# A change to a kernel

A Trainium2 kernel in raw Bass. Each change is traced through the code before it is run; then its result is given, and at the end why.

## The inputs

From the reference program:

~~~python
D_MODEL = 2048
BATCH = 1
SEQ = 256
DEPTH = 1
DEC_BATCH = 8
DEC_SEQ = 1
PAST_LEN = 2048
PAGE_SIZE = 128
D_MIX = D_MODEL
D_HGRN = D_MIX // 2
HGRN_DK = 128
HGRN_DV = 128
HGRN_HEADS = D_HGRN // HGRN_DV
D_FORGET = HGRN_HEADS * HGRN_DK
D_POOL = D_MIX - D_HGRN
POOL_WINDOWS = (2, 4, 8, 16)
N_POOL = len(POOL_WINDOWS)
D_PG = D_POOL // N_POOL
POOL_BUF = max(POOL_WINDOWS) - 1
D_IN = 2 * D_FORGET + 2 * D_HGRN + D_POOL
D_FF = -(-(8 * D_MODEL) // (3 * 256)) * 256
PLE_DIM = 256
CHUNK = 16
EPS = 1e-6
kernel_name = "hymba_hgrn2_multiscale_pool_decoder"
_drawn_inputs = setup_inputs
def setup_inputs(seed: int = 0) -> dict:
    key = jax.random.key(seed)
    ks = jax.random.split(key, 20)
    f32 = jnp.float32
    def nrm(k, shape, scale):
        return jax.random.normal(k, shape, f32) * scale
    def gain(k, shape):
        return 1.0 + 0.02 * jax.random.normal(k, shape, f32)
    return {
        'x_prompt': nrm(ks[0], (BATCH, SEQ, D_MODEL), 1.0),
        'x_sample': nrm(ks[1], (DEC_BATCH, DEC_SEQ, D_MODEL), 1.0),
        'state_hgrn': nrm(ks[2], (DEPTH, DEC_BATCH, HGRN_HEADS, HGRN_DK, HGRN_DV), 0.5),
        'state_pool': nrm(ks[3], (DEPTH, DEC_BATCH, POOL_BUF, D_POOL), 1.0),
        'p_prompt': nrm(ks[4], (DEPTH, BATCH, SEQ, PLE_DIM), 1.0),
        'p_sample': nrm(ks[5], (DEPTH, DEC_BATCH, DEC_SEQ, PLE_DIM), 1.0),
        'g_mix': gain(ks[6], (DEPTH, D_MODEL)),
        'w_in': nrm(ks[7], (DEPTH, D_MODEL, D_IN), D_MODEL ** -0.5),
        'lb_logits': nrm(ks[8], (DEPTH, D_FORGET), 0.5),
        'g_head': gain(ks[9], (DEPTH, HGRN_DV)),
        'w_pool': nrm(ks[10], (DEPTH, N_POOL, D_PG, D_PG), D_PG ** -0.5),
        'pool_scale': gain(ks[11], (DEPTH, D_POOL)),
        'w_out': nrm(ks[12], (DEPTH, D_MIX, D_MODEL), D_MIX ** -0.5),
        'g_ffn': gain(ks[13], (DEPTH, D_MODEL)),
        'w_gate_up': nrm(ks[14], (DEPTH, D_MODEL, 2 * D_FF), D_MODEL ** -0.5),
        'w_down': nrm(ks[15], (DEPTH, D_FF, D_MODEL), D_FF ** -0.5),
        'w_ple': nrm(ks[16], (DEPTH, PLE_DIM, D_MODEL), PLE_DIM ** -0.5),
        'g_ple': gain(ks[17], (DEPTH, D_MODEL)),
        'w_ple_gate': nrm(ks[18], (DEPTH, D_MODEL, D_MODEL), D_MODEL ** -0.5),
        'g_final': gain(ks[19], (D_MODEL,)),
    }
def setup_inputs(seed=0):
    import zlib
    import numpy as np
    out = dict(_drawn_inputs(seed))
    spreads = {}
    factors = {'g_head': 7.106, 'pool_scale': 5.444, 'g_ffn': 4.746, 'g_ple': 7.438, 'g_final': 2.91}
    for name, (base, spread) in spreads.items():
        noise = np.random.default_rng([zlib.crc32(name.encode()), seed]).standard_normal(out[name].shape)
        drawn = base * np.exp(spread * noise) if base else spread * noise
        out[name] = __import__('jax').numpy.asarray(drawn.astype(out[name].dtype))
    for name, factor in factors.items():
        out[name] = (out[name] * factor).astype(out[name].dtype)
    return out
~~~

## The kernel

This version passes the check below. Parts that the changes do not touch are left out, as marked.

~~~python
from contextlib import ExitStack
import numpy as np
import concourse.bass as bass
from concourse import mybir
ALU = mybir.AluOpType
ACT = mybir.ActivationFunctionType
F32 = mybir.dt.float32
F16 = mybir.dt.float16
U8 = mybir.dt.uint8
P = 128
D = 2048
KT = D // P
SEQ = 256
NSAMP = 8
TOK = SEQ + NSAMP
HEADS = 8
# ... lines 17 to 24 left out
EPS = 1e-6
LEVELS = 8
COLS = 512
BLOCK_KT = 2
TPG = COLS // P
RAW_SLOTS = 4
HL_SLOTS = 8
AHEAD = 4
WSCALE = 1024.0
NSCALE = 8.0
HSCALE = 0.25
C_N = 1.0 / (WSCALE * NSCALE)
# ... lines 37 to 39 left out
QSCALE = DK ** -0.5
# ... lines 41 to 46 left out
NVEC = sum(n for _, n in VEC_ROWS)
# ... lines 48 to 91 left out
S_IN = Stage(None, 10, 8)
OUT_GROUPS = D // COLS
S_OUT_O, S_OUT_P = [], []
for _ in range(OUT_GROUPS):
    S_OUT_O.append(Stage(S_OUT_O[-1] if S_OUT_O else S_IN, 1, 4))
S_POOL = Stage(S_OUT_O[-1], 1, 2, closed=True)
for _ in range(OUT_GROUPS):
# ... lines 99 to 107 left out
IN_KIND = ("q", "f", "v", "q", "f", "v", "g", "g", "u", "u")
IN_HALF = (0, 0, 0, 1, 1, 1, 0, 1, 0, 1)
IN_GATED = (0, 1, 3, 4, 6, 7)
IN_BLOCKS = S_IN.b_end
QUAD_AT = (17, 41)
SAMPLE_AT = (26, 38, 50, 58)
BUF_AT, U_LAST_AT, OSS_AT = 44, (73, 81), 70
RMS_AT, ROOT_AT, SAMPLE_ROOT_AT = 64, 65, 71
# ... lines 116 to 122 stand in the diff
MIX_BLOCKS += [(st, 0, j) for st in S_OUT_P for j in range(4)]
# ... lines 124 to 135 stand in the diff
        _r = _b - QUAD_AT[_c]
        if _r == 0:
            JOBS += [(f"dg_{_c}_{a}", "dve") for a in range(2)]
        elif _r in range(2, 16, 2):
            JOBS += [(f"lv_{_c}_{_r // 2 - 1}", "dve")]
        elif _r in (9, 11):
            JOBS += [(f"vt_{2 * _c + (_r - 9) // 2}", "act")]
# ... lines 143 to 160 left out
    if _b in U_LAST_AT:
# ... lines 162 to 164 left out
    if _b in O_MIX_AT:
# ... lines 166 to 168 left out
Y_AT = (4, 5, 6)
# ... lines 170 to 172 left out
Y_LAST, Y_CUT = (KT - 1) * P, (KT - 1) * P // 2
JOB = {name: n for n, (name, _) in enumerate(JOBS)}
JOB_BANKS = 4
MASKS = P + (LEVELS - 1) * (P // 2)
# ... lines 177 to 180 left out
def drain_of(name):
    return JOBS[JOB[name]][1], drained_value(JOB[name])
def build(nc, io):
    with ExitStack() as ctx:
        def sb(name, shape, dt=F32):
            return ctx.enter_context(nc.sbuf_tensor(name, shape, dt))
        def sem(name):
            return ctx.enter_context(nc.semaphore(name))
        raw = sb("raw", [P, RAW_SLOTS, BLOCK_KT * COLS])
        hi = sb("hi", [P, HL_SLOTS, BLOCK_KT * COLS], F16)
        lo = sb("lo", [P, HL_SLOTS, BLOCK_KT * COLS], F16)
        nrm = sb("nrm", [P, KT * TOK])
        mix = sb("mix", [P, KT * TOK])
        xe = sb("xe", [P, 3 * D])
        big = sb("big", [P, 6 * HEADS * TOK])
        hid = sb("hid", [P, KT * TOK])
        n_hi = nrm[:, 0:KT * TOK // 2].bitcast(F16).rearrange("p (k t) -> p k t", t=TOK)
        n_lo = nrm[:, KT * TOK // 2:].bitcast(F16).rearrange("p (k t) -> p k t", t=TOK)
        m_hi = mix[:, 0:KT * TOK // 2].bitcast(F16).rearrange("p (k t) -> p k t", t=TOK)
        m_lo = mix[:, KT * TOK // 2:].bitcast(F16).rearrange("p (k t) -> p k t", t=TOK)
        x_tok = xe[:, 0:2 * D].rearrange("p (a d) -> p a d", a=2)
        x_smp = xe[0:NSAMP, 2 * D:3 * D]
        e_all = xe[:, 0:KT * TOK].rearrange("p (k t) -> p k t", t=TOK)
        h_all = hid[:, :].rearrange("p (k t) -> p k t", t=TOK)
        def part(n):
            return big[:, n * HEADS * TOK:(n + 1) * HEADS * TOK].rearrange("p (h t) -> p h t", t=TOK)
        q_all, f_all, k_all, v_all, sg_all, u_all = (part(n) for n in range(6))
        pd_all = u_all
        FFW = FT * TOK // 2
# ... lines 210 to 216 stand in the diff
        junk = big[:, 4 * D:5 * D]
        masks_f = big[:, 5 * D:5 * D + MASKS]
        e_sq, e_ssq = mix[:, 0:TOK], mix[:, TOK:2 * TOK]
        y_tok = big[:, 0:2 * D].rearrange("p (a d) -> p a d", a=2)
        y_smp = big[0:NSAMP, 2 * D:3 * D]
        pd_hi = big[:, 0:HEADS * TOK // 2].bitcast(F16).rearrange("p (k t) -> p k t", t=TOK)
        pd_lo = big[:, HEADS * TOK // 2:HEADS * TOK].bitcast(F16).rearrange("p (k t) -> p k t", t=TOK)
        scores = mix[:, 0:1536].rearrange("p (a h t) -> p a h t", a=3, h=4)
# ... lines 225 to 240 left out
        gate_t = sb("gate_t", [P, TPG, TOK])
        a32 = sb("a32", [P, 2, TOK])
        tg32 = sb("tg32", [P, 2, TOK])
        ident = sb("ident", [P, P])
        ones = sb("ones", [P, P])
        ident16 = sb("ident16", [P, P], F16)
        masks = sb("masks", [P, MASKS], U8)
        rcnt = sb("rcnt", [P, 4, 16])
        win_sel = sb("win_sel", [NSAMP * POOL_BUF, 4, NSAMP])
        vec = sb("vec", [P, NVEC])
        gm8 = sb("gm8", [P, KT])
        gf8 = sb("gf8", [P, KT])
        gh8 = sb("gh8", [P, 1])
        ps8 = sb("ps8", [P, 8])
        lbt = sb("lbt", [P, 4, 8])
        nomlb = sb("nomlb", [P, 8])
        ss = sb("ss", [P, 3])
        rs = sb("rs", [P, 3])
        rt = sb("rt", [P, HEADS * 2])
        ss_o = sb("ss_o", [P, HEADS, 2])
        rs_o = sb("rs_o", [P, HEADS, 2])
        o_smp = sb("o_smp", [P, HEADS, NSAMP])
        o_sq = sb("o_sq", [P, HEADS, NSAMP])
        o_ms = sb("o_ms", [P, HEADS, NSAMP])
        pt_hi = sb("pt_hi", [P, 2, TOK], F16)
        pt_lo = sb("pt_lo", [P, 2, TOK], F16)
# ... lines 267 to 272 stand in the diff
        hi_done, lo_done, used = sem("hi_done"), sem("lo_done"), sem("used")
        acc_done, acc_free = sem("acc_done"), sem("acc_free")
        gate_ready = sem("gate_ready")
        job_done = sem("job_done")
        drained = {"act": sem("drained_act"), "dve": sem("drained_dve")}
        x_in = [sem("x_in0"), sem("x_in1"), sem("x_in_smp")]
        id_in, c_in, v_in, p_in, buf_in = sem("id_in"), sem("c_in"), sem("v_in"), sem("p_in"), sem("buf_in")
# ... lines 280 to 286 stand in the diff
        lev_ready, tot_ready, zero_ready = sem("lev_ready"), sem("tot_ready"), sem("zero_ready")
        sf_out = sem("sf_out")
        pool_ready, pd_hi_ready, pd_ready = sem("pool_ready"), sem("pd_hi_ready"), sem("pd_ready")
        mix_tmp, mix_hi, mix_ready = sem("mix_tmp"), sem("mix_hi"), sem("mix_ready")
        chain = sem("chain")
        esum_ready, hsq_ready, diag_ready = sem("esum_ready"), sem("hsq_ready"), sem("diag_ready")
        out_chain, ffn_chain, down_chain, gate_chain = (sem(n) for n in ("out_chain", "ffn_chain", "down_chain", "gate_chain"))
        e_rstd, e_ready, osq_ready, kv4_ready, xn_bc, rs_final = sem("e_rstd"), sem("e_ready"), sem("osq_ready"), sem("kv4_ready"), sem("xn_bc"), sem("rs_final")
        y_scaled_dve, y_scaled_act = sem("y_scaled_dve"), sem("y_scaled_act")
        rs0_ready, xn_act = sem("rs0_ready"), sem("xn_act")
        ff_ready, hg_ready, xn_o = sem("ff_ready"), sem("hg_ready"), sem("xn_o")
# ... lines 298 to 300 left out
        def y_bank(eng, name):
            eng.wait_ge(job_done, job_value(name))
# ... lines 303 to 315 left out
        def _(sp):
# ... lines 317 to 376 left out
        def _(pool):
# ... lines 378 to 380 left out
            for name, n in VEC_ROWS:
                at = VEC_AT[name][0]
                src = io[name].rearrange("a (k p) -> (a k) p", p=P) if name != "g_final" else \
# ... lines 384 to 419 left out
        def _(act):
            def split(st, i, j):
                act.wait_ge(landed[st.raw_slot(j)], 16 * st.landed(i, j))
                b = st.block(i, j)
                if not (isinstance(b, int) and b < HL_SLOTS):
                    act.wait_ge(used, b - st.hl_before(i, j) + 1)
                nc.scalar.activation(hi[:, st.hl_slot(j), :], raw[:, st.raw_slot(j), :], ACT.Copy,
                                     scale=WSCALE).then_inc(hi_done, 1)
            def gates(st, i, ns, c, j=0, reuse=False):
                for n in ns:
# ... lines 430 to 432 left out
                    nc.scalar.activation(gate_t[:, n, :], acc[:, n, 0:TOK], ACT.Sigmoid, scale=c).then_inc(gate_ready, 1)
            def group(st, i, evac, nxt=None, between=None):
                for j in range(AHEAD, st.bpg):
                    split(st, i, j)
                    if between and j == AHEAD + 1:
                        between()
                if nxt is None:
                    for j in range(AHEAD):
                        split(st, i + 1, j)
                else:
                    for j in range(min(AHEAD, nxt.bpg)):
                        split(nxt, 0, j)
# ... lines 445 to 472 stand in the diff
                    return
                dst = v_all if IN_KIND[i] == "v" else u_all
                for n in range(TPG):
                    wait_tile(act, S_IN, i, n)
                    nc.scalar.activation(dst[:, TPG * IN_HALF[i] + n, :], acc[:, n, 0:TOK], ACT.Copy, scale=C_N)\
                        .then_inc(acc_free, 1)
            def quad_part(c, r):
                if r in (9, 11):
                    name = f"vt_{2 * c + (r - 9) // 2}"
                    wait_job(name)
                    nc.scalar.activation(v_tok[:, r - 9:r - 7], wrk[:, JOB[name] % JOB_BANKS, :]
                                         .rearrange("p (h a v) -> p h a v", h=2, a=2), ACT.Copy).then_inc(drained["act"], 1)
                elif r == 16:
                    wait_job(f"cr_{c}")
                    nc.scalar.activation(scores[:, 2], wrk[:, JOB[f"cr_{c}"] % JOB_BANKS, :]
                                         .rearrange("p (h t) -> p h t", h=4), ACT.Copy).then_inc(drained["act"], 1)
                elif r in (18, 19):
                    name = f"ks_{2 * c + r - 18}"
                    wait_job(name)
                    nc.scalar.activation(k_end_tok[:, 2 * r - 36:2 * r - 34], wrk[:, JOB[name] % JOB_BANKS, :]
                                         .rearrange("p (h a v) -> p h a v", h=2, a=2), ACT.Copy).then_inc(drained["act"], 1)
                elif r in (20, 21):
# ... lines 495 to 499 left out
                    for h in range(2):
                        for a in range(2):
                            nc.scalar.activation((a32, tg32)[h][:, a, 0:P], o_ps[:, h, a, :], ACT.Square,
                                                 accum_out=ss_o[:, 2 * p + h, a:a + 1])
# ... lines 504 to 527 left out
            def x_tile(k):
                wait_job(f"xt_{k}")
                nc.scalar.activation(h_all[:, k, 0:SEQ], wrk[:, JOB[f"xt_{k}"] % JOB_BANKS, 0:SEQ], ACT.Copy)\
                    .then_inc(drained["act"], 1)
# ... lines 532 to 541 left out
            def square_h(i):
                for n in range(TPG):
                    act.wait_ge(acc_free, S_OUT_P[i].tile(0, n) + 1)
                    act.wait_ge(out_chain, i * TPG + (n + 1))
                    nc.scalar.activation(gate_t[:, n, :], h_all[:, i * TPG + n, :], ACT.Square).then_inc(hsq_ready, 1)
            for b in range(MIX_END):
                st, i, j = MIX_BLOCKS[b]
                if st is S_IN and j == 7:
                    evict_in(i)
                if st is S_POOL:
# ... lines 552 to 562 stand in the diff
                for c in range(QUADS):
                    quad_part(c, b - QUAD_AT[c])
                for p in range(PAIRS):
                    sample_part(p, b - SAMPLE_AT[p])
                if b in U_LAST_AT:
                    n = U_LAST_AT.index(b)
                    wait_job(f"ut_{n}")
                    nc.scalar.activation(u_last[:, n * 512:(n + 1) * 512],
                                         wrk[0:POOL_BUF + NSAMP, JOB[f"ut_{n}"] % JOB_BANKS, :], ACT.Copy)\
                        .then_inc(drained["act"], 1)
                if b == PD_HI_AT:
                    act.wait_ge(pool_ready, len(WINDOWS))
                    act.wait_ge(pd_ready, 1)
                    nc.scalar.activation(pd_hi, pd_all, ACT.Copy, scale=NSCALE).then_inc(pd_hi_ready, 1)
                if b == ROOT_AT:
                    act.wait_ge(mean_ready, 2)
                    nc.scalar.activation(rs_o[:], rs_o[:], ACT.Sqrt).then_inc(rstd_ready, 1)
                if b == SAMPLE_ROOT_AT:
                    act.wait_ge(mean_ready, 3)
                    nc.scalar.activation(o_sq[:], o_sq[:], ACT.Sqrt).then_inc(rstd_ready, 1)
# ... lines 583 to 587 left out
            for j in range(4):
                split(S_FFN, 0, j)
                for n in range(TPG):
                    wait_tile(act, S_PLE, 0, n, j)
                    nc.scalar.activation(e_all[:, TPG * j + n, :], acc[:, n, 0:TOK], ACT.Copy, scale=C_N)\
                        .then_inc(acc_free, 1)
                if j == 0:
                    act.wait_ge(mean_ready, 4)
                    nc.scalar.activation(rs[:], rs[:], ACT.Sqrt).then_inc(rstd_ready, 1)
                for k in ((), range(0, 2), range(2, 6), range(6, KT))[j]:
                    act.wait_ge(xn_ready, 2 + k + 1)
                    nc.scalar.activation(n_hi[:, k, :], ntmp(k), ACT.Copy).then_inc(n_hi_ready, 1)
            with act.Fori(0, S_FFN.groups - 1) as i:
                group(S_FFN, i, lambda: gates(S_FFN, i, range(2), C_FFN))
            group(S_FFN, S_FFN.groups - 1, lambda: gates(S_FFN, S_FFN.groups - 1, range(2), C_FFN), S_DOWN)
            act.wait_ge(mean_ready, 5)
            nc.scalar.activation(rstd_bc, rstd_bc, ACT.Sqrt).then_inc(rstd_ready, 1)
            with act.Fori(0, S_DOWN.groups - 1) as i:
                group(S_DOWN, i, lambda: None)
            group(S_DOWN, S_DOWN.groups - 1, lambda: None, S_GATE)
            act.wait_ge(e_ready, KT)
# ... lines 609 to 612 left out
            def y_taken(c):
                nc.scalar.activation(y_tok[:, 1, y_cols(c)], y_bank(act, f"yp_{c}_1")[:, 0:len(Y_GROUPS[c]) * P], ACT.Copy)\
                    .then_inc(drained["act"], 1)
# ... lines 616 to 629 left out
            for n, cols in enumerate((slice(0, Y_CUT), slice(Y_CUT, Y_LAST))):
# ... lines 631 to 636 left out
                if n == 1:
                    act.wait_ge(drained["act"], drain_of("yl_1")[1])
                    cols = slice(Y_CUT, D)
                act.dma_start(io["y_prompt"][0, P:SEQ, cols], y_tok[:, 1, cols]).then_inc(stored, 16)
        @block.vector
        def _(dve):
            links = [0]
            stt, ts, tt = nc.vector.scalar_tensor_tensor, nc.vector.tensor_scalar, nc.vector.tensor_tensor
            def link(ins):
                if isinstance(ins, str):
                    dve.wait_ge(drained["dve"], drain_of(ins)[1])
                    return
                links[0] += 1
                ins.then_inc(chain, 1)
                dve.wait_ge(chain, links[0])
            def split(st, i, j):
                dve.wait_ge(hi_done, st.block(i, j) + 1)
                stt(lo[:, st.hl_slot(j), :], raw[:, st.raw_slot(j), :], WSCALE, hi[:, st.hl_slot(j), :],
                    ALU.mult, ALU.subtract).then_inc(lo_done, 1)
# ... lines 656 to 664 left out
            def wait_job(name):
                dve.wait_ge(job_done, job_value(name))
            def newton(r, v, tmp):
                link(stt(tmp, r, -0.5, r, ALU.mult, ALU.mult))
                link(tt(tmp, tmp, v, ALU.mult))
                return stt(r, tmp, 1.5, r, ALU.add, ALU.mult)
            def token_rstd(name, n):
                ts(ss[:, 0:2], bank(name)[:, 0:2], 1.0 / D, EPS, ALU.mult, ALU.add)
                link(drain(ts(ss[0:NSAMP, 2:3], bank(name)[0:NSAMP, 2:3], 1.0 / D, EPS, ALU.mult, ALU.add), name))
                nc.vector.reciprocal(rs[:], ss[:]).then_inc(mean_ready, 1)
                dve.wait_ge(rstd_ready, n)
                return newton(rs[:], ss[:], rt[:, 0:3])
            def rstd_row(name, n):
                link(drain(ts(h_sq, bank(name)[:, 0:TOK], 1.0 / D, EPS, ALU.mult, ALU.add), name))
                nc.vector.reciprocal(rstd_bc, h_sq).then_inc(mean_ready, 1)
                dve.wait_ge(rstd_ready, n)
                return newton(rstd_bc, h_sq, tg32[:, 0, :])
            def drain(ins, name):
                ins.then_inc(drained["dve"], 1)
# ... lines 684 to 734 stand in the diff
                return one(x, i, n).rearrange("p a t -> p (a t)")
            def evict_in(i):
                if i not in IN_GATED:
                    return
                gate0, at = IN_GATED.index(i) * TPG, TPG * IN_HALF[i]
                for n in range(TPG):
# ... lines 741 to 746 left out
                    else:
                        dst, scale = (q_all, C_N * QSCALE) if IN_KIND[i] == "q" else (sg_all, C_N)
                        stt(dst[:, k, :], acc[:, n, 0:TOK], scale, gate_t[:, n, :], ALU.mult, ALU.mult).then_inc(acc_free, 1)
# ... lines 750 to 776 left out
            def sample_halves(c):
# ... lines 778 to 783 left out
                src = [x[:, hs, SEQ:TOK].unsqueeze(3).to_broadcast([P, 4, NSAMP, 2]) for x in (k_all, v_all)]
# ... lines 785 to 890 left out
            def out_tiles(st, i):
                for n in range(TPG):
                    wait_tile(dve, st, 0, n)
                    h = h_all[:, i * TPG + n, :]
                    stt(h, acc[:, n, 0:TOK], C_N, h, ALU.mult, ALU.add).then_inc(acc_free, 1)
            def out_sums(i):
                for n in range(TPG):
                    dve.wait_ge(hsq_ready, i * TPG + (n + 1))
                    dve.wait_ge(out_chain, i * TPG + (TPG + n))
                    tt(h_ssq, h_ssq, gate_t[:, n, :], ALU.add).then_inc(out_chain, 1)
            for b in range(MIX_END):
# ... lines 902 to 904 left out
                if st in S_OUT_O and j == 3:
                    if st is S_OUT_O[0]:
                        dve.wait_ge(drained["act"], drain_of(f"xt_{KT - 1}")[1])
                    out_tiles(st, S_OUT_O.index(st))
                if st is S_POOL:
                    pooled(j)
                if st in S_OUT_P and j == 3 and st is not S_OUT_P[-1]:
                    dve.wait_ge(acc_free, st.tile(0, 0))
                    out_tiles(st, S_OUT_P.index(st))
# ... lines 914 to 924 stand in the diff
                    wait_job("sb")
                    drain(nc.vector.tensor_copy(sb_sum[:].rearrange("p k b -> p (k b)"), bank("sb")[:, 0:64]), "sb")
                if b in WINDOW_AT:
                    window(WINDOW_AT.index(b))
                if b == U_LAST_AT[1]:
                    sample_windows()
                if b == RMS_AT:
                    dve.wait_ge(drained["act"], drain_of(f"o_{PAIRS - 1}")[1])
                    link(ts(ss_o[:], ss_o[:], 1.0 / P, EPS, ALU.mult, ALU.add))
                    nc.vector.reciprocal(rs_o[:], ss_o[:]).then_inc(mean_ready, 1)
                if b == ROOT_AT + 1:
                    dve.wait_ge(rstd_ready, 3)
                    link(newton(rs_o[:], ss_o[:], rt[:].rearrange("p (h a) -> p h a", a=2)))
                if b == OSS_AT - 1:
                    dve.wait_ge(drained["dve"], drain_of(f"os_{PAIRS - 1}")[1])
                    tt(o_sq[:], o_smp[:], o_smp[:], ALU.mult).then_inc(osq_ready, 1)
                if b == SAMPLE_ROOT_AT + 1:
                    dve.wait_ge(rstd_ready, 4)
# ... lines 943 to 974 left out
            ts(diag_smp, ident[0:NSAMP, 0:NSAMP], rs[0:NSAMP, 2:3], None, ALU.mult).then_inc(diag_ready, 1)
            split(S_FFN, 0, 1)
            wait_job("hb")
            for k in range(KT + 2):
                if k < KT:
                    if k in (4, 8):
                        split(S_FFN, 0, 1 + k // 4)
                    if k >= 4:
                        dve.wait_ge(n_ready, k - 3)
                    n_part = stt(ntmp(k), h_all[:, k, :], gf8[:, k:k + 1], bank("hb")[:, 0:TOK], ALU.mult, ALU.mult)
                    n_part.then_inc(xn_ready, 1)
                    if k == KT - 1:
                        dve.wait_ge(xn_ready, 2 + KT)
                        drain(nc.vector.memset(e_ssq, 0.0), "hb")
                if k >= 2:
                    dve.wait_ge(n_hi_ready, KT + k - 1)
                    tt(n_lo[:, k - 2, :], ntmp(k - 2), n_hi[:, k - 2, :], ALU.subtract).then_inc(n_ready, 1)
            def evac_ffn(i):
                for n in range(2):
                    dve.wait_ge(gate_ready, i * 2 + (SIG_FFN + n + 1))
                    stt(tg32[:, n, :], acc[:, n, 0:TOK], C_FFN, gate_t[:, n, :], ALU.mult, ALU.mult).then_inc(acc_free, 1)
                dve.wait_ge(acc_free, S_FFN.tile(i, 2))
                for n in range(2):
                    wait_tile(dve, S_FFN, i, 2 + n)
                    stt(a32[:, n, :], acc[:, 2 + n, 0:TOK], C_FFN, tg32[:, n, :], ALU.mult, ALU.mult).then_inc(acc_free, 1)
                dve.wait_ge(acc_free, S_FFN.tile(i, 4))
                fh = ff_hi[:, bass.ds(i * 2, 2), :]
                ts(fh, a32[:], 1.0, None, ALU.mult).then_inc(ffn_chain, 1)
                dve.wait_ge(ffn_chain, i + 1)
                tt(ff_lo[:, bass.ds(i * 2, 2), :], a32[:], fh, ALU.subtract).then_inc(ff_ready, 1)
            def square_e(i):
                e = tile_of(e_all, i, 0) if isinstance(i, int) else e_all[:, bass.ds(i, 1)].rearrange("p a t -> p (a t)")
                tt(e_sq, e, e, ALU.mult).then_inc(esum_ready, 1)
                dve.wait_ge(esum_ready, i * 2 + 1)
                tt(e_ssq, e_ssq, e_sq, ALU.add).then_inc(esum_ready, 1)
# ... lines 1010 to 1103 left out
        def _(pe):
            mm = nc.tensor.matmul
            def stream(st, i, x_hi, x_lo, ready=None, layout=None, sigmoid_frees=False, woven=None):
                for j in range(st.bpg):
                    pe.wait_ge(lo_done, st.block(i, j) + 1)
                    if ready:
                        ready(j)
                    small = woven(j) if woven else iter(())
                    narrow = st.one_tile(i)
                    for n in (j // 2,) if narrow else range(TPG):
                        if j == 0 or st.closed or (narrow and j % 2 == 0):
                            t = st.tile(i, n, j)
                            if sigmoid_frees:
                                pe.wait_ge(gate_ready, t - (S_GATE.t0 - SIG_GATE) - (TPG - 1))
                            elif not (isinstance(t, int) and t < TPG):
                                pe.wait_ge(acc_free, t - (TPG - 1))
                        out = acc[:, n, 0:TOK]
                        for kk in range(8 if narrow else BLOCK_KT):
                            at, kt = layout(j, n, kk) if layout else (kk * COLS + n * P, BLOCK_KT * j + kk)
                            if narrow:
                                at, kt = kk * P, 8 * (j % 2) + kk
                            wh = hi[:, st.hl_slot(j), at:at + P]
                            wl = lo[:, st.hl_slot(j), at:at + P]
                            first = kk == 0 and (j == 0 or st.closed)
                            final = kk == BLOCK_KT - 1 and (j == st.bpg - 1 or st.closed)
                            if narrow:
                                first, final = kk == 0 and j % 2 == 0, kk == 7 and j % 2 == 1
                            mm(out, wh, x_hi[:, kt, :], start=first, stop=False)
                            next(small, None)
                            mm(out, wh, x_lo[:, kt, :], start=False, stop=False)
                            next(small, None)
                            last = mm(out, wl, x_hi[:, kt, :], start=False, stop=final)
                            if narrow:
                                if kk == 7:
                                    last.then_inc(used, 1)
                            elif kk == BLOCK_KT - 1:
                                if n == TPG - 1:
                                    last.then_inc(used, 1)
                                elif final:
                                    last.then_inc(acc_done, 1)
                            next(small, None)
                    for _ in small:
                        pass
            def job(name):
                n = JOB[name]
# ... lines 1149 to 1176 stand in the diff
                for n in range(8):
                    at = 16 * (p % 2) + 4 * (n % 4)
                    last = nc.tensor.transpose(out[:, n * P:(n + 1) * P],
                                               kv_wide[p // 2][:, n // 4, at:at + 4, :].rearrange("p c r -> p (c r)"),
                                               ident16[:])
                    if n == 7:
                        last.then_inc(job_done, 1)
                    yield
            def prompt_v(p):
                out = job(f"vt_{p}")
                for n in range(4):
                    last = nc.tensor.transpose(out[:, n * P:(n + 1) * P],
                                               v_all[:, 2 * p + n // 2, (n % 2) * P:(n % 2 + 1) * P], ident[:])
                    if n == 3:
                        last.then_inc(job_done, 1)
                    yield
            def outer(p, bs):
                if bs[0] == 0:
                    pe.wait_ge(drained["act"], drain_of(f"kv_{p}")[1])
# ... lines 1196 to 1312 left out
            def last_u(n):
                pe.wait_ge(acc_free, (9 + n) * TPG)
                out = job(f"ut_{n}")
                for k in range(4):
                    last = nc.tensor.transpose(out[0:POOL_BUF + NSAMP, k * P:(k + 1) * P],
                                               u_all[:, 4 * n + k, SEQ - POOL_BUF:TOK], ident[:])
                    if k == 3:
                        last.then_inc(job_done, 1)
                    yield
            def sample_sums():
                out = job("oss")
                pe.wait_ge(osq_ready, 1)
                mm(out[:, 0:64], ones[:], o_sq[:].rearrange("p h b -> p (h b)"), start=True, stop=True).then_inc(job_done, 1)
                yield
            def o_features(j):
                out = job(f"ot_{j}")
                pe.wait_ge(xn_o, 4 * (j + 1))
                for n in range(4):
                    last = nc.tensor.transpose(out[:, n * P:(n + 1) * P], o_tok[:, 2 * j + n // 2, n % 2, :], ident[:])
# ... lines 1332 to 1343 stand in the diff
                yield
# ... lines 1345 to 1353 stand in the diff
                for c in range(QUADS):
                    yield from quad_jobs(c, b - QUAD_AT[c])
                for p in range(PAIRS):
                    yield from sample_jobs(p, b - SAMPLE_AT[p])
                if b == BUF_AT:
                    yield from buffer_sums()
# ... lines 1360 to 1367 left out
            def out_ready(j):
                if j == 0:
                    pe.wait_ge(drained["dve"], drain_of("ot_1")[1])
                    pe.wait_ge(mix_ready, 2)
                if j == 2:
                    pe.wait_ge(drained["dve"], drain_of(f"ot_{PAIRS - 1}")[1])
            for i, st in enumerate(S_OUT_O):
                stream(st, 0, m_hi, m_lo, ready=out_ready if i == 0 else None,
                       woven=lambda j: in_jobs(IN_BLOCKS + 4 * i + j))
# ... lines 1377 to 1423 left out
            stream(S_GATE, S_GATE.groups - 1, n_hi, n_lo, sigmoid_frees=True,
                   woven=lambda j: y_transposes(Y_AT.index(j)) if j in Y_AT else iter(()))
# ... lines 1426 to 1446 left out
def _constants():
    s, t = np.arange(P)[:, None], np.arange(P)[None, :]
    masks = [s == t]
# ... lines 1450 to 1452 left out
    masks = np.concatenate(masks, 1).astype(np.float32)
# ... lines 1454 to 1462 left out
def kernel(**inputs):
# ... lines 1464 to 1466 left out
    arrays, io = {}, {}
    given = {n: np.ascontiguousarray(inputs[n]) for n in _INS} | _constants()
    for name, a in given.items():
        arrays[f"in_{name}_dram"] = a
        io[name] = nc.dram_tensor(f"in_{name}_dram", a.shape, mybir.dt.from_np(a.dtype), kind="ExternalInput").ap()
    for name, shape in _OUTS:
        io[name] = nc.dram_tensor(f"out_{name}_dram", shape, F32, kind="ExternalOutput").ap()
# ... lines 1474 to 1476 left out
~~~

## The check

Each version is built for the chip and then run in the instruction-level simulator with its race detector on. The run must end, and the outputs must be finite and agree with the reference within bounds. A version can fail by a data race, a semaphore race, a deadlock, NaN or inf, wrong values, a read of memory that it has not written, or a refusal by the build. The simulator fills memory that was never written with NaN and refuses most reads of bytes that still belong to an earlier tile.

## Change 1, to the kernel above

~~~diff
--- before.py
+++ after.py
@@ -116,7 +116,10 @@
 O_NORM_AT, O_MIX_AT, SAMPLE_MIX_AT = (66, 67, 69, 71), (68, 70, 72, 74), 74
 WINDOW_AT = (75, 77, 82, 84)
 PD_HI_AT, PD_LO_AT = 86, 88
-X_AT = 8
+X_AT, PT_AT, EXP_AT, CONST_AT = 8, 16, 2, 4
+IDLE_MMS = (24, 16, 8, 16)
+HALF_D = D // 2
+EARLY_SPLITS = (2, 4, 8, 12, 14)
 MIX_BLOCKS = [(S_IN, b // 8, b % 8) for b in range(IN_BLOCKS)]
 MIX_BLOCKS += [(st, 0, j) for st in S_OUT_O for j in range(4)]
 MIX_BLOCKS += [(S_POOL, 0, j) for j in range(2)]
@@ -124,12 +127,11 @@
 MIX_END = len(MIX_BLOCKS)
 POOL_AT = IN_BLOCKS + 4 * OUT_GROUPS
 MIX_BLOCKS += [(S_PLE, 0, j) for j in range(4)]
-JOBS = [("vec", "dve")]
+JOBS = [("xs", "dve"), ("xq", "dve"), ("vec", "dve")]
 JOBS += [(f"n1_{k}", "dve") for k in range(KT)]
-JOBS += [(f"pt_{k}", "dve") for k in range(2)]
 for _b in range(MIX_END):
-    if _b == X_AT:
-        JOBS += [("xs", "act")]
+    if _b == PT_AT:
+        JOBS += [(f"pt_{k}", "dve") for k in range(2)]
     if _b in range(X_AT, X_AT + KT // 2):
         JOBS += [(f"xt_{2 * (_b - X_AT) + _n}", "act") for _n in range(2)]
     for _c in range(QUADS):
@@ -210,7 +212,6 @@
         ff_hi = big[:, 0:FFW].bitcast(F16).rearrange("p (k t) -> p k t", t=TOK)
         ff_lo = big[:, FFW:2 * FFW].bitcast(F16).rearrange("p (k t) -> p k t", t=TOK)
         xn_tok = big[:, 0:2 * D].rearrange("p (a d) -> p a d", a=2)
-        xn_smp = big[0:NSAMP, 2 * D:3 * D]
         ple_tok = big[:, 3 * D:3 * D + 2 * PLE].rearrange("p (a d) -> p a d", a=2)
         ple_smp = big[0:NSAMP, 3 * D + 2 * PLE:3 * D + 3 * PLE]
         vec_rows = big[0:NVEC, 3 * D + 3 * PLE:3 * D + 3 * PLE + P]
@@ -267,6 +268,12 @@
         h_sq, h_ssq = a32[:, 0, :], a32[:, 1, :]
         rstd_bc = gate_t[:, TPG - 1, :]
         diag, diag_smp = tg32[:, 0, 0:SEQ], tg32[0:NSAMP, 1, 0:NSAMP]
+        ss10, rs10, nt10 = (gate_t[:, n, 0:2 + NSAMP] for n in range(3))
+        sq_act, sq_dve = gate_t[:, 3, 0:2], gate_t[:, 3, 8:10]
+        xs_sq = mix[:, 0:KT * NSAMP].rearrange("p (k b) -> p k b", b=NSAMP)
+        xs_n = mix[:, KT * NSAMP:2 * KT * NSAMP].rearrange("p (k b) -> p k b", b=NSAMP)
+        xs_ssq = mix[:, 2 * KT * NSAMP:2 * KT * NSAMP + NSAMP]
+        idle16 = hi[:, HL_SLOTS - 1, 0:TOK]
         acc = ctx.enter_context(nc.psum_tensor("acc", [P, TPG, 512], F32))
         wrk = ctx.enter_context(nc.psum_tensor("wrk", [P, JOB_BANKS, 512], F32))
         landed = [sem(f"landed{s}") for s in range(RAW_SLOTS)]
@@ -280,7 +287,7 @@
         state_in = [sem("state_in0"), sem("state_in1")]
         state_out = [sem("state_out0"), sem("state_out1")]
         stored, buf_stored = sem("stored"), sem("buf_stored")
-        const_ready = sem("const_ready")
+        const_ready, idle_ready, xq_ready, ns_ready = sem("const_ready"), sem("idle_ready"), sem("xq_ready"), sem("ns_ready")
         sq_ready, mean_ready, rstd_ready, xn_ready = sem("sq_ready"), sem("mean_ready"), sem("rstd_ready"), sem("xn_ready")
         n_hi_ready, n_ready = sem("n_hi_ready"), sem("n_ready")
         q16_ready, s_hi_ready, s_lo_ready = sem("q16_ready"), sem("s_hi_ready"), sem("s_lo_ready")
@@ -445,28 +452,33 @@
                 evac()
             def wait_job(name):
                 act.wait_ge(job_done, job_value(name))
+            act.dma_start(ident[:], io["c_ident"]).then_inc(id_in, 16)
             act.dma_start(x_smp, io["x_sample"][:, 0, :]).then_inc(x_in[2], 16)
-            act.dma_start(ident[:], io["c_ident"]).then_inc(id_in, 16)
             act.wait_ge(const_ready, 1)
-            for n, a in enumerate((2, 0, 1)):
+            nc.scalar.activation(rs[:], ss[:], ACT.Sqrt)
+            for a in range(2):
                 act.wait_ge(x_in[a], 16)
-                if n:
-                    act.wait_ge(sq_ready, n)
-                m, src = (NSAMP, x_smp) if a == 2 else (P, x_tok[:, a, :])
-                nc.scalar.activation(junk[0:m, :], src, ACT.Square, accum_out=ss[0:m, a:a + 1]).then_inc(sq_ready, 1)
+                if a:
+                    act.wait_ge(sq_ready, a)
+                nc.scalar.activation(junk[:, 0:HALF_D], x_tok[:, a, 0:HALF_D], ACT.Square, accum_out=sq_act[:, a:a + 1])\
+                    .then_inc(sq_ready, 1)
             act.wait_ge(mean_ready, 1)
-            nc.scalar.activation(rs[:], rs[:], ACT.Sqrt).then_inc(rstd_ready, 1)
+            nc.scalar.activation(rs10, rs10, ACT.Sqrt).then_inc(rstd_ready, 1)
+            split(S_IN, 0, 0)
             act.wait_ge(rs0_ready, 1)
-            nc.scalar.activation(xn_tok[:, 1, :], x_tok[:, 1, :], ACT.Copy, scale=rs[:, 1:2]).then_inc(xn_act, 1)
-            split(S_IN, 0, 0)
+            def x_scaled(c):
+                cols = slice(c * COLS, (c + 1) * COLS)
+                nc.scalar.activation(xn_tok[:, 1, cols], x_tok[:, 1, cols], ACT.Copy, scale=rs10[:, 1:2]).then_inc(xn_act, 1)
+            x_scaled(1)
             act.wait_ge(const_ready, 2)
             for k in range(KT):
-                if k % 4 == 2 and k > 4:
-                    split(S_IN, 0, k // 4)
+                if k in EARLY_SPLITS:
+                    split(S_IN, 0, EARLY_SPLITS.index(k) + 1)
+                if k in (2, 4):
+                    x_scaled(k // 2 + 1)
                 wait_job(f"n1_{k}")
-                nc.scalar.activation(n_hi[:, k, :], wrk[:, JOB[f"n1_{k}"] % JOB_BANKS, 0:TOK], ACT.Copy,
+                nc.scalar.activation(n_hi[:, k, 0:SEQ], wrk[:, JOB[f"n1_{k}"] % JOB_BANKS, 0:SEQ], ACT.Copy,
                                      scale=gm8[:, k:k + 1]).then_inc(n_hi_ready, 1)
-            nc.scalar.activation(lbt[:, 1, :], lbt[:, 0, :], ACT.Exp).then_inc(rstd_ready, 1)
             def evict_in(i):
                 if i in IN_GATED:
                     gates(S_IN, i, range(TPG), C_N)
@@ -552,11 +564,11 @@
                     pooled(j)
                 if st in S_OUT_P and j == 3 and st is not S_OUT_P[-1]:
                     square_h(S_OUT_P.index(st))
-                split(*MIX_BLOCKS[b + AHEAD])
-                if b == X_AT:
-                    wait_job("xs")
-                    nc.scalar.activation(h_all[:, :, SEQ:TOK], wrk[:, JOB["xs"] % JOB_BANKS, 0:KT * NSAMP]
-                                         .rearrange("p (k b) -> p k b", b=NSAMP), ACT.Copy).then_inc(drained["act"], 1)
+                if b + AHEAD > len(EARLY_SPLITS):
+                    split(*MIX_BLOCKS[b + AHEAD])
+                if b == EXP_AT:
+                    act.wait_ge(const_ready, 3)
+                    nc.scalar.activation(lbt[:, 1, :], lbt[:, 0, :], ACT.Exp).then_inc(rstd_ready, 1)
                 if b in range(X_AT, X_AT + KT // 2):
                     for n in range(2):
                         x_tile(2 * (b - X_AT) + n)
@@ -684,51 +696,80 @@
                 return name
             def bank(name):
                 return wrk[:, JOB[name] % JOB_BANKS, :]
+            nc.vector.memset(idle16, 0.0).then_inc(idle_ready, 1)
             nc.vector.memset(ones[:], 1.0)
-            nc.vector.memset(ss[:], 1.0).then_inc(const_ready, 1)
-            dve.wait_ge(sq_ready, 3)
-            link(ts(ss[:], ss[:], 1.0 / D, EPS, ALU.mult, ALU.add))
-            nc.vector.reciprocal(rs[:], ss[:]).then_inc(mean_ready, 1)
-            dve.wait_ge(rstd_ready, 1)
-            newton(rs[:], ss[:], rt[:, 0:3]).then_inc(rs0_ready, 1)
-            dve.wait_ge(rs0_ready, 1)
-            dve.wait_ge(x_in[2], 16)
-            dve.wait_ge(x_in[0], 16)
-            ts(xn_smp, x_smp, rs[0:NSAMP, 2:3], None, ALU.mult).then_inc(xn_ready, 1)
-            ts(xn_tok[:, 0, :], x_tok[:, 0, :], rs[:, 0:1], None, ALU.mult).then_inc(xn_ready, 1)
+            nc.vector.memset(ss[:], 1.0)
+            nc.vector.memset(ss10, 1.0).then_inc(const_ready, 1)
+            dve.wait_ge(const_ready, 1)
+            def half_squares(a):
+                dve.wait_ge(x_in[a], 16)
+                x = x_tok[:, a, HALF_D:]
+                link(nc.vector.tensor_tensor_reduce(junk[:, HALF_D:], x, x, 1.0, 0.0, ALU.mult, ALU.add, sq_dve[:, a:a + 1]))
+            wait_job("xs")
+            x_s = h_all[:, :, SEQ:TOK]
+            link(drain(nc.vector.tensor_copy(x_s, bank("xs")[:, 0:KT * NSAMP].rearrange("p (k b) -> p k b", b=NSAMP)), "xs"))
+            link(tt(xs_sq, x_s, x_s, ALU.mult))
+            nc.vector.reduce_sum(xs_ssq, xs_sq.rearrange("p k b -> p b k"), axis=mybir.AxisListType.X).then_inc(xq_ready, 1)
+            half_squares(0)
+            wait_job("xq")
+            drain(ts(ss10[:, 2:], bank("xq")[:, 0:NSAMP], 1.0 / D, EPS, ALU.mult, ALU.add), "xq")
+            half_squares(1)
+            dve.wait_ge(sq_ready, 2)
+            link(tt(ss10[:, 0:2], sq_act, sq_dve, ALU.add))
+            link(ts(ss10[:, 0:2], ss10[:, 0:2], 1.0 / D, EPS, ALU.mult, ALU.add))
+            dve.wait_ge(drained["dve"], drain_of("xq")[1])
+            nc.vector.reciprocal(rs10, ss10).then_inc(mean_ready, 1)
             wait_job("vec")
             drain(nc.vector.tensor_copy(vec[:], bank("vec")[:, 0:NVEC]), "vec")
-            dve.wait_ge(drained["dve"], 1)
+            dve.wait_ge(drained["dve"], drain_of("vec")[1])
             def v(name):
                 at, n = VEC_AT[name]
                 return vec[:, at:at + n]
-            ts(gf8[:], v("g_ffn"), NSCALE, None, ALU.mult)
-            ts(gh8[:], v("g_head"), NSCALE, None, ALU.mult)
-            ts(ps8[:], v("pool_scale"), NSCALE * C_N, None, ALU.mult)
-            link(ts(gm8[:], v("g_mix"), NSCALE, None, ALU.mult))
-            tt(lbt[:, 0, :], v("lb_logits"), v("lb_logits"), ALU.subtract).then_inc(const_ready, 1)
+            ts(gm8[:], v("g_mix"), NSCALE, None, ALU.mult).then_inc(const_ready, 1)
             dve.wait_ge(const_ready, 2)
+            link(tt(xs_n, x_s, gm8[:].unsqueeze(2).to_broadcast([P, KT, NSAMP]), ALU.mult))
+            dve.wait_ge(rstd_ready, 1)
+            newton(rs10, ss10, nt10).then_inc(rs0_ready, 1)
+            dve.wait_ge(rs0_ready, 1)
+            def x_scaled(a, c):
+                cols = slice(c * COLS, (c + 1) * COLS)
+                ts(xn_tok[:, a, cols], x_tok[:, a, cols], rs10[:, a:a + 1], None, ALU.mult).then_inc(xn_ready, 1)
+            for a in range(2):
+                x_scaled(a, 0)
+            link(tt(xs_n, xs_n, rs10[:, 2:].unsqueeze(1).to_broadcast([P, KT, NSAMP]), ALU.mult))
+            link(nc.vector.tensor_copy(n_hi[:, :, SEQ:TOK], xs_n))
+            tt(n_lo[:, :, SEQ:TOK], xs_n, n_hi[:, :, SEQ:TOK], ALU.subtract).then_inc(ns_ready, 1)
+            x_scaled(0, 1)
             split(S_IN, 0, 0)
             for k in range(KT):
-                if k % 4 == 2 and k > 4:
-                    split(S_IN, 0, k // 4)
+                if k in EARLY_SPLITS:
+                    split(S_IN, 0, EARLY_SPLITS.index(k) + 1)
+                if k in (2, 4):
+                    x_scaled(0, k // 2 + 1)
                 dve.wait_ge(n_hi_ready, k + 1)
-                drain(stt(n_lo[:, k, :], bank(f"n1_{k}")[:, 0:TOK], gm8[:, k:k + 1], n_hi[:, k, :],
+                drain(stt(n_lo[:, k, 0:SEQ], bank(f"n1_{k}")[:, 0:SEQ], gm8[:, k:k + 1], n_hi[:, k, 0:SEQ],
                           ALU.mult, ALU.subtract), f"n1_{k}")
-            dve.wait_ge(rstd_ready, 2)
-            dve.wait_ge(c_in, 48)
-            nc.vector.tensor_copy(ident16[:], ident[:])
-            link(nc.vector.tensor_copy(masks[:], masks_f))
-            link(nc.vector.reciprocal(lbt[:, 2, :], lbt[:, 1, :]))
-            link(tt(lbt[:, 2, :], lbt[:, 1, :], lbt[:, 2, :], ALU.mult))
-            link(tt(lbt[:, 0, :], lbt[:, 2, :], lbt[:, 2, :], ALU.subtract))
-            link(ts(lbt[:, 3, :], lbt[:, 0, :], -1.0, 1.0, ALU.mult, ALU.add))
-            ts(nomlb[:], lbt[:, 3, :], -1.0, None, ALU.mult)
-            for k in range(2):
-                wait_job(f"pt_{k}")
-                link(ts(pt_hi[:, k, :], bank(f"pt_{k}")[:, 0:TOK], NSCALE, None, ALU.mult))
-                drain(stt(pt_lo[:, k, :], bank(f"pt_{k}")[:, 0:TOK], NSCALE, pt_hi[:, k, :],
-                          ALU.mult, ALU.subtract), f"pt_{k}")
+            def vectors():
+                ts(gf8[:], v("g_ffn"), NSCALE, None, ALU.mult)
+                ts(gh8[:], v("g_head"), NSCALE, None, ALU.mult)
+                ts(ps8[:], v("pool_scale"), NSCALE * C_N, None, ALU.mult)
+                tt(lbt[:, 0, :], v("lb_logits"), v("lb_logits"), ALU.subtract).then_inc(const_ready, 1)
+            def constants():
+                dve.wait_ge(rstd_ready, 2)
+                dve.wait_ge(c_in, 48)
+                nc.vector.tensor_copy(ident16[:], ident[:])
+                link(nc.vector.tensor_copy(masks[:], masks_f))
+                link(nc.vector.reciprocal(lbt[:, 2, :], lbt[:, 1, :]))
+                link(tt(lbt[:, 2, :], lbt[:, 1, :], lbt[:, 2, :], ALU.mult))
+                link(tt(lbt[:, 0, :], lbt[:, 2, :], lbt[:, 2, :], ALU.subtract))
+                link(ts(lbt[:, 3, :], lbt[:, 0, :], -1.0, 1.0, ALU.mult, ALU.add))
+                link(ts(nomlb[:], lbt[:, 3, :], -1.0, None, ALU.mult))
+            def ple_tokens():
+                for k in range(2):
+                    wait_job(f"pt_{k}")
+                    link(ts(pt_hi[:, k, :], bank(f"pt_{k}")[:, 0:TOK], NSCALE, None, ALU.mult))
+                    drain(stt(pt_lo[:, k, :], bank(f"pt_{k}")[:, 0:TOK], NSCALE, pt_hi[:, k, :],
+                              ALU.mult, ALU.subtract), f"pt_{k}")
             def one(x, i, n=0):
                 return x[:, bass.ds(i * TPG + n, 1)]
             def tile_of(x, i, n):
@@ -914,11 +955,18 @@
                     out_sums(S_OUT_P.index(st))
                 for c in range(QUADS):
                     quad_update(c, b - QUAD_AT[c])
-                split(*MIX_BLOCKS[b + AHEAD])
+                if b + AHEAD > len(EARLY_SPLITS):
+                    split(*MIX_BLOCKS[b + AHEAD])
                 for c in range(QUADS):
                     quad_rest(c, b - QUAD_AT[c])
                 for p in range(PAIRS):
                     sample_rest(p, b - SAMPLE_AT[p])
+                if b == 0:
+                    vectors()
+                if b == CONST_AT:
+                    constants()
+                if b == PT_AT:
+                    ple_tokens()
                 if b in (24, 48):
                     sample_halves(b // 24 - 1)
                 if b == BUF_AT:
@@ -1149,28 +1197,58 @@
                 if n >= JOB_BANKS:
                     pe.wait_ge(drained[JOBS[n - JOB_BANKS][1]], drained_value(n - JOB_BANKS))
                 return wrk[:, n % JOB_BANKS, :]
-            def tokens_to_features(out, src, smp, k):
-                for a in range(2):
-                    nc.tensor.transpose(out[:, a * P:(a + 1) * P], src[:, a, k * P:(k + 1) * P], ident[:])
-                return nc.tensor.transpose(out[:, SEQ:TOK], smp[:, k * P:(k + 1) * P], ident[0:NSAMP, 0:NSAMP])
+            def idle_matmuls(n):
+                for _ in range(n):
+                    mm(wrk[:, JOB_BANKS - 1, 0:TOK], idle16[:, 0:P], idle16, start=True, stop=True)
+            pe.wait_ge(idle_ready, 1)
+            idle_matmuls(IDLE_MMS[0])
             pe.wait_ge(id_in, 16)
+            pe.wait_ge(x_in[2], 16)
+            out = job("xs")
+            for k in range(KT):
+                last = nc.tensor.transpose(out[:, k * NSAMP:(k + 1) * NSAMP], x_smp[:, k * P:(k + 1) * P],
+                                           ident[0:NSAMP, 0:NSAMP])
+            last.then_inc(job_done, 1)
+            idle_matmuls(IDLE_MMS[1])
+            pe.wait_ge(const_ready, 1)
+            pe.wait_ge(xq_ready, 1)
+            mm(job("xq")[:, 0:NSAMP], ones[:], xs_ssq, start=True, stop=True).then_inc(job_done, 1)
+            idle_matmuls(IDLE_MMS[2])
             pe.wait_ge(v_in, 16 * len(VEC_ROWS))
             nc.tensor.transpose(job("vec")[:, 0:NVEC], vec_rows, ident[0:NVEC, 0:NVEC]).then_inc(job_done, 1)
-            pe.wait_ge(xn_ready, 2)
-            pe.wait_ge(xn_act, 1)
-            def n_transposes(c):
-                for k in range(4 * c, 4 * c + 4):
-                    tokens_to_features(job(f"n1_{k}"), xn_tok, xn_smp, k).then_inc(job_done, 1)
-            n_transposes(0)
+            idle_matmuls(IDLE_MMS[3])
+            def n_features(k):
+                out = job(f"n1_{k}")
+                if k % 4 == 0:
+                    pe.wait_ge(xn_ready, 2 + k // 4)
+                    pe.wait_ge(xn_act, k // 4)
+                nc.tensor.transpose(out[:, 0:P], xn_tok[:, 0, k * P:(k + 1) * P], ident[:])
+                yield
+                nc.tensor.transpose(out[:, P:SEQ], xn_tok[:, 1, k * P:(k + 1) * P], ident[:]).then_inc(job_done, 1)
+                yield
+            for k in range(4):
+                for _ in n_features(k):
+                    pass
+            def first_ready(j):
+                if j == 0:
+                    pe.wait_ge(ns_ready, 1)
+                pe.wait_ge(drained["dve"], drain_of(f"n1_{2 * j + 1}")[1])
             def first_jobs(j):
-                if j < 3:
-                    n_transposes(j + 1)
-                if j == 3:
-                    pe.wait_ge(p_in, 32)
-                    for k in range(2):
-                        tokens_to_features(job(f"pt_{k}"), ple_tok, ple_smp, k).then_inc(job_done, 1)
-                pe.wait_ge(drained["dve"], drain_of(f"n1_{2 * j + 1}")[1])
-            stream(S_IN, 0, n_hi, n_lo, ready=first_jobs)
+                for k in (2 * j + 4, 2 * j + 5):
+                    if k < KT:
+                        yield from n_features(k)
+            stream(S_IN, 0, n_hi, n_lo, ready=first_ready, woven=first_jobs)
+            def ple_features():
+                pe.wait_ge(p_in, 32)
+                outs = [job(f"pt_{k}") for k in range(2)]
+                for k, out in enumerate(outs):
+                    for a in range(2):
+                        nc.tensor.transpose(out[:, a * P:(a + 1) * P], ple_tok[:, a, k * P:(k + 1) * P], ident[:])
+                        yield
+                for k, out in enumerate(outs):
+                    nc.tensor.transpose(out[:, SEQ:TOK], ple_smp[:, k * P:(k + 1) * P], ident[0:NSAMP, 0:NSAMP])\
+                        .then_inc(job_done, 1)
+                yield
             def sample_kv(p):
                 pe.wait_ge(kv4_ready, p // 2 + 1)
                 out = job(f"kv_{p}").bitcast(F16)
@@ -1332,12 +1410,6 @@
                     if n == 3:
                         last.then_inc(job_done, 1)
                     yield
-            def x_samples():
-                out = job("xs")
-                for k in range(KT):
-                    last = nc.tensor.transpose(out[:, k * NSAMP:(k + 1) * NSAMP], x_smp[:, k * P:(k + 1) * P],
-                                               ident[0:NSAMP, 0:NSAMP])
-                last.then_inc(job_done, 1)
             def x_features(k):
                 out = job(f"xt_{k}")
                 nc.tensor.transpose(out[:, 0:P], x_tok[:, 0, k * P:(k + 1) * P], ident[:])
@@ -1345,9 +1417,8 @@
                 nc.tensor.transpose(out[:, P:SEQ], x_tok[:, 1, k * P:(k + 1) * P], ident[:]).then_inc(job_done, 1)
                 yield
             def in_jobs(b):
-                if b == X_AT:
-                    x_samples()
-                    yield
+                if b == PT_AT:
+                    yield from ple_features()
                 if b in range(X_AT, X_AT + KT // 2):
                     for n in range(2):
                         yield from x_features(2 * (b - X_AT) + n)
~~~

### Trace

1. Hunks in order.
- Constants: `X_AT, PT_AT, EXP_AT, CONST_AT = 8, 16, 2, 4`, idle counts, `EARLY_SPLITS`.
- `JOBS`: starts `xs`, `xq`, `vec` (dve), then n1; `pt_k` move to block 16; act `xs` goes.
- Buffers: `xn_smp` removed; `ss10`, `rs10`, `nt10`, `sq_act`, `sq_dve` in `gate_t`; `xs_sq`, `xs_n`, `xs_ssq` in `mix`; `idle16` in `hi` slot 7.
- Semaphores: `idle_ready`, `xq_ready`, `ns_ready` added.
- ACT prologue: half squares, `rs10` sqrt, scaling of `xn_tok[:, 1]` by chunks on `xn_act`, n_hi only 0:SEQ.
- ACT mix loop: splits skipped for blocks up to 5; `Exp` at b=2; sample copy removed.
- DVE prologue: samples normalized in feature layout; `xn_tok` chunks on `xn_ready`; vectors, constants and ple moved into the loop.
- DVE mix loop: the same skip, calls at b=0, 4, 16.
- PE: idle matmuls, `xs`, `xq`, woven n1 and pt transposes.

2. Do the idle matmuls collide in PSUM? They write `wrk` bank 3. Job indices: xs 0, xq 1, vec 2, n1_0 3. All idle calls precede n1_0 on PE's in-order queue, and DVE reads only banks 0, 1 and 2 in that time. `idle16` is written by DVE before `idle_ready`; ACT overwrites slot 7 when it splits block 7 at b=3, after `wait_job("n1_15")`, which lies behind every idle matmul on PE. Closed.

3. Job slots. n1_1 (index 4) waits for xs drained, n1_2 for xq, n1_3 for vec, n1_4 (index 7) for n1_0. DVE drains xs, xq, vec, n1 in that order. xt_0 is index 19, xt_15 index 34, pt_0 35 (bank 3), pt_1 36 (bank 0). pt_0 needs xt_12, which ACT drains at b=14; PE is at block 16. No cycle there.

4. Does the first stream deadlock? Stream j=0 needs `lo_done` 1 and `ns_ready` 1, both given before DVE's k loop, and weaves n1_4, n1_5. j=1 needs block 1, split at k=2 after n1_1; it weaves 6, 7. j=2 needs block 2 (k=4), weaves 8, 9. j=3 needs block 3 (k=8), after n1_7 from j=1. j=4 needs block 4 (k=12), after n1_11 from j=3. j=5 needs block 5 (k=14), after n1_13 from j=4. j=6 needs block 6, split at b=2 since 2+4 > 5. ACT makes its `hi` splits at the same k. Blocks 0 to 5 once each, then 6 on: no gap, no repeat.

5. Producer counts for n1 groups: k=0 waits `xn_ready` 2, `xn_act` 0; k=4 waits 3 and 1; k=8 waits 4 and 2; k=12 waits 5 and 3. DVE's increments: `x_scaled(a, 0)` twice gives 2, `x_scaled(0, 1)` gives 3, k=2 gives 4, k=4 gives 5. ACT gives 1, 2, 3. They meet exactly. The total of `xn_ready` after the prologue is therefore 5; before the change it was 2 (`xn_smp` and `xn_tok[:, 0, :]`).

6. Who else waits on `xn_ready`? Its later users are printed and not in the diff. ACT: `act.wait_ge(xn_ready, 2 + k + 1)`, then `activation(n_hi[:, k, :], ntmp(k), ACT.Copy)`. DVE: `n_part.then_inc(xn_ready, 1)` per k, and `dve.wait_ge(xn_ready, 2 + KT)`. With base 5, the write of `ntmp(0)` raises the value to 6, and `ntmp(k)` to 6+k. ACT's wait for k=0 asks for 3, true since the prologue; k=1 asks for 4, k=2 asks for 5, also true already. For k=3 it asks for 6, met by the write of `ntmp(0)`. For k=15 it asks for 18, met by the write of `ntmp(12)`. Each wait is three writes early.

7. Could some other wait order ACT behind DVE? At j=1 ACT has passed `mean_ready` 4 and issued the Sqrt with `rstd_ready`. Then come `split(S_FFN, 0, 1)`, which needs raw data and a free slot, and `wait_tile(act, S_PLE, 0, n, j)`, which follows PE's PLE matmuls. DVE writes `ntmp(0)` only after the Newton step that needs that Sqrt, after `diag_smp`, its own `split(S_FFN, 0, 1)` and `wait_job("hb")`. `hb` is a PE job built from diag; the S_PLE tile wait does not name it, and its place in the weave is in left-out lines. Even if PE gave `hb` before the tile, that would put DVE's write merely at liberty to begin, not complete before ACT's read. `n_ready` runs DVE-side and `n_hi_ready` runs from ACT to DVE. So nothing covers the write of `ntmp(k)` before ACT's read of it, neither for k=0 to 2 nor for the later ones.

8. Is the base perhaps compensated in between? A left-out line could wait on `xn_ready`, but no shown line can lower it, and the 2 in both printed waits belongs to the old total. Left-out increments would only raise the count in both versions alike. The mismatch of 3 stands.

9. Other counted semaphores. `mean_ready`: prologue 1, then 2 at RMS, as before. `rstd_ready`: rs10 gives 1, Exp 2; ROOT waits 3, consistent. `const_ready`: memset 1, gm8 2, lb_logits 3; Exp waits 3, DVE's `constants` waits `rstd_ready` 2. `sq_ready`: now two, waited at 2; later uses, if any, are left out. `n_hi_ready`: KT in the prologue, and `KT + k - 1` later matches.

10. Lifetimes. ple_tok holds big columns 6144 to 6656 and ple_smp up to 6912; v_all starts at 6336 and is first written at b=23, after PE's block 16 reads, through the tile wait. k_all heads 4 to 7 come at b=39. masks_f at 10240 to 10816 is copied at b=4, before sg and u. `gate_t` is first reused at b=15, after `rs10` is spent. The `mix` scratch precedes scores. These hold, as far as the printed lines go.

11. Operand rules. `xs_ssq` is [P, 8] in SBUF as moving operand, `ones` is set before `const_ready` 1. `tensor_tensor_reduce` has both inputs in SBUF on all 128 partitions; the Trainium skill does not say its argument order. The sample products use broadcasts with matching [P, 16, 8] shapes.

12. Weighing: the prologue is ordered, and no deadlock appears. The stale base of `xn_ready` lets ACT read `ntmp(k)` while DVE's write of it is unordered, on every schedule for a detector that works from waits. Wrong values could follow from the same cause, but the race should be reported first. Forecast: a data race in the FFN norm on `ntmp`.

Verdict before the run: it fails with a data race (chance of passing: 4 in 100).

### Result

The version read memory that it had not written, or went out of bounds.

~~~text
RuntimeError: Attempt to read data for sbuf tensor a32 (id: 21) accessed memory that's partially uninitialized
~~~

## Trying a fix

Steps 6 and 7 found it: `xn_ready` leaves the prologue at 5, but later waits assume 2. The message names `a32`, so likely `ntmp`, whose definition is left out, lies there and ACT read it unwritten. Counting later chunks separately restores 2 for every wait, left-out ones included.

~~~diff
--- before.py
+++ after.py
@@ -289,4 +289,5 @@
         stored, buf_stored = sem("stored"), sem("buf_stored")
         const_ready, idle_ready, xq_ready, ns_ready = sem("const_ready"), sem("idle_ready"), sem("xq_ready"), sem("ns_ready")
+        xc_ready = sem("xc_ready")
         sq_ready, mean_ready, rstd_ready, xn_ready = sem("sq_ready"), sem("mean_ready"), sem("rstd_ready"), sem("xn_ready")
         n_hi_ready, n_ready = sem("n_hi_ready"), sem("n_ready")
@@ -734,5 +735,6 @@
             def x_scaled(a, c):
                 cols = slice(c * COLS, (c + 1) * COLS)
-                ts(xn_tok[:, a, cols], x_tok[:, a, cols], rs10[:, a:a + 1], None, ALU.mult).then_inc(xn_ready, 1)
+                ts(xn_tok[:, a, cols], x_tok[:, a, cols], rs10[:, a:a + 1], None, ALU.mult)\
+                    .then_inc(xc_ready if c else xn_ready, 1)
             for a in range(2):
                 x_scaled(a, 0)
@@ -1221,5 +1223,6 @@
                 out = job(f"n1_{k}")
                 if k % 4 == 0:
-                    pe.wait_ge(xn_ready, 2 + k // 4)
+                    pe.wait_ge(xn_ready, 2)
+                    pe.wait_ge(xc_ready, k // 4)
                     pe.wait_ge(xn_act, k // 4)
                 nc.tensor.transpose(out[:, 0:P], xn_tok[:, 0, k * P:(k + 1) * P], ident[:])
~~~

The two chunk-0 writes raise `xn_ready` to 2, and chunks 1 to 3 raise `xc_ready` to 1, 2 and 3, exactly what `n_features` asks at k = 4, 8 and 12. ACT's wait for `2 + k + 1` then counts the write of `ntmp(k)`. One semaphore is added. The changed totals of `sq_ready` and `xn_act` could still upset a left-out wait, and the aborted run may have hidden a later race. A pass is likelier than not. Chance of passing: 79 in 100.

The patched version passed the check.

The pass confirms the miscount as the cause: `xn_ready` is back to two prologue increments, and `xc_ready` carries the chunk order. The same patch also mends `dve.wait_ge(xn_ready, 2 + KT)`, which the try does not name. That `ntmp` lies in `a32` remains the try's guess at left-out lines. It costs one more semaphore and one more wait in `n_features`; PE waits for the same writes as before. The patched version was not run on a chip.

## Why change 1 failed

A counted wait guards a write only if the increments that can come before that write's own are fewer than the wait's count. Before the change two prologue increments preceded `ntmp(0)`, so `act.wait_ge(xn_ready, 2 + k + 1)` could be met only by the write of `ntmp(k)`.

A chip could be harmed too. The Trainium skill's overview page says that engines synchronize only through semaphores, so ACT may take stale bytes into `n_hi` (not run).

The trace in hindsight. Steps 5 to 7 reached the cause. Step 12 went wrong in turning it into a forecast of "a data race". It assumed that the detector would report the unordered pair first, and never asked what those bytes held if the read really ran first. Before the FFN norm `a32[:, 0, :]` is filled only to column 255 (`0:SEQ`), while the copy to `n_hi[:, k, :]` takes TOK columns. With the stated check for unwritten memory, a refused read was a likely outcome, though the unprinted `ntmp` left the buffer open.

Step 6 quoted `dve.wait_ge(xn_ready, 2 + KT)` but did not follow it. In the failing version it too passes three writes early.

Step 10 says `gate_t` is first reused at b=15. `IN_GATED` contains 0, so `gates` runs at b=7. Its conclusion survives: ACT has by then passed `wait_job("n1_15")`, which lies behind the scaled chunks.

To carry over. When a change alters how often a counting semaphore is raised in one phase, recount the base in every later wait on it. If a wait is already met before its producer starts, check whether the bytes it guards were ever fully written before naming the failure a race.
